# A change to a kernel

A Trainium2 kernel in raw Bass. Each change is traced through the code before it is run; then its result is given, and at the end why.

## The inputs

From the reference program:

~~~python
D_MODEL = 1024
BATCH = 1
SEQ = 512
DEPTH = 1
DEC_BATCH = 8
DEC_SEQ = 4
PAST_LEN = 1024
PAGE_SIZE = 128
HEAD_DIM = 64
CONV_CH = D_MODEL // 4
WINDOWS = (128, 512, 2048)
DILATIONS = (1, 4, 16)
N_DIL_GROUPS = len(WINDOWS)
HEADS_PER_GROUP = (D_MODEL - CONV_CH) // (N_DIL_GROUPS * HEAD_DIM)
N_ATTN_HEADS = N_DIL_GROUPS * HEADS_PER_GROUP
ATTN_WIDTH = N_ATTN_HEADS * HEAD_DIM
N_STEPS = WINDOWS[0] // DILATIONS[0]
N_KEYS = N_STEPS + 1
BLK = 128
CONV_K = 3
N_BUCKETS = 32
MAX_DISTANCE = WINDOWS[-1]
N_EXPERTS = 64
TOP_K = 8
N_ROUTE_GROUPS = 8
TOPK_GROUPS = 4
D_EXPERT = D_MODEL // 4
ROUTED_SCALE = 2.5
MOE_CHUNK = 512
RMS_EPS = 1e-6
N_PROJ = 3 * ATTN_WIDTH + 3 * CONV_CH
kernel_name = 'hymba_dilated_swa_shortconv_moe_step'
~~~

The reference program's inputs, by name, type and shape:

~~~text
x_prompt: float32 [1, 512, 1024]
x_sample: float32 [8, 4, 1024]
c_prompt: float32 [1, 1024]
c_sample: float32 [8, 1024]
cache_k_w128: float32 [1, 8, 128, 4, 64]
cache_v_w128: float32 [1, 8, 128, 4, 64]
cache_k_w512: float32 [1, 8, 512, 4, 64]
cache_v_w512: float32 [1, 8, 512, 4, 64]
cache_k_w2048: float32 [1, 8, 1024, 4, 64]
cache_v_w2048: float32 [1, 8, 1024, 4, 64]
state_conv: float32 [1, 8, 2, 256]
rel_bias: float32 [32, 12]
norm1_g: float32 [1, 1024]
norm2_g: float32 [1, 1024]
w_ada: float32 [1, 1024, 6144]
b_ada: float32 [1, 6144]
w_in: float32 [1, 1024, 3072]
q_norm_g: float32 [1, 64]
k_norm_g: float32 [1, 64]
conv_w: float32 [1, 3, 256]
w_o: float32 [1, 1024, 1024]
w_router: float32 [1, 1024, 64]
b_router: float32 [1, 64]
w_gate_e: float32 [1, 64, 1024, 256]
w_up_e: float32 [1, 64, 1024, 256]
w_down_e: float32 [1, 64, 256, 1024]
w_gate_s: float32 [1, 1024, 256]
w_up_s: float32 [1, 1024, 256]
w_down_s: float32 [1, 256, 1024]
~~~

## The kernel

This version passes the check below. Parts that the changes do not touch are left out, as marked.

~~~python
from contextlib import ExitStack
import numpy as np
import concourse.bass as bass
from concourse import mybir
F32 = mybir.dt.float32
BF16 = mybir.dt.bfloat16
I32 = mybir.dt.int32
ALU = mybir.AluOpType
ACT = mybir.ActivationFunctionType
AX = mybir.AxisListType.X
P = 128
D = 1024
KD = D // P
SEQ = 512
DIL = 4
PT_ = SEQ // DIL
B = 8
T = 4
NS = B * T
NTOK = SEQ + NS
TILES = 5
SAMPLE = 4
ORDER = [4, 0, 1, 2, 3]
G = 3
H = 4
DH = 64
GW = H * DH
AW = G * GW
CC = 256
NE = 64
FE = 256
NPROJ = 3 * AW + 3 * CC
WB = (128, 512, 1024)
DILS = (1, 4, 16)
STEPS = 128
NEG = -1.0e30
EPS = 1e-6
SEC = 6 * D
ADA_W = 256
ADA_N = SEC // ADA_W
ADA_1 = 2 * D // ADA_W
PJ_W = 384
WO_W = (384, 384, 256)
RING = 3
KB = 3
VB = 7
SLOT = KD * PJ_W
NVEC = 9
VL = 2 * P
KEYS = (128, 128, 64)
SEG = tuple(k + NS for k in KEYS)
SOFF = (0, SEG[0], SEG[0] + SEG[1])
SW = sum(SEG)
HROW = D + NE
TR = NTOK + P
ET = 3
ROLES = 4
QUART = NE // ROLES
CAPS = (160, 96, 64, 64)
UNIT = 64
ITERS = 2 * QUART
FAR = 1024.0
PLACES = ((0, 0, 128, 0), (1, 128, 96, 0), (0, 224, 32, 128), (2, 256, 64, 0), (3, 320, 64, 0))
BLOCKS = (((0, 0, 128),), ((1, 0, 32), (1, 32, 64), (1, 64, 96), (0, 96, 128)), ((2, 0, 64), (3, 64, 128)))
PARTS = (((0, 0, 128, 0),), ((1, 0, 96, 1), (0, 96, 128, 3)), ((2, 0, 64, 2), (3, 64, 128, 4)))
def bucket(dist):
    if dist < 16:
        return dist
    large = 16 + int(np.float32(np.log(np.float32(dist) / np.float32(16))) / np.float32(np.log(2048 / 16))
                     * np.float32(16))
    return min(large, 31)
CST = {}
# ... lines 73 to 78 left out
CSTW = _off
def constants():
    c = np.zeros((P, CSTW), np.float32)
    def put(name, a):
        o, w = CST[name]
        c[:, o:o + w] = a
# ... lines 85 to 158 left out
KSEG = (((0, 0, 256), (1, 256, 384)), ((1, 0, 128), (2, 128, 384)))
def row_writes():
    out, total, sample_q = [], [0, 0, 0], 0
    for z in range(20):
        sample = ORDER[z % 5] == SAMPLE
        if z < 10:
            sample_q += 16 * sample
            out.append(("q", sample_q) if sample else (None, 0))
        else:
            total[z % 3] += 16 if sample else 32
            out.append((z % 3, total[z % 3]))
    return out, total
KN_OUT, KOUT = row_writes()
WIDE = [(g, b) for g in (1, 2) for b in range(B)]
VUNITS = [WIDE[0]]
# ... lines 174 to 176 left out
SPV = []
for _g, _b in VUNITS:
    SPV.append((SPV[-1] if SPV else 0) + (T if _g else 1))
FIRST_COPIES = 8
COPY_ROWS = (32, 128, 256)
COPY_UNITS = (2, 5)
COPY_STEPS = range(4, 18, 2)
CONV = (14, 16)
def pj_done(z):
    return z + 1 + 3 * min(z // 5 + 1, 6)
def wo_done(u):
    return u + 1 + 3 * (u // 5 + 1)
YB = (0, 1, 4, 5)
# ... lines 190 to 205 left out
def build(nc, a, out):
    (y_p, y_s, kp0, vp0, kp1, vp1, kp2, vp2, conv_p, ks0, vs0, ks1, vs1, ks2, vs2, conv_s) = out
    k_prompt, v_prompt, k_sample, v_sample = (kp0, kp1, kp2), (vp0, vp1, vp2), (ks0, ks1, ks2), (vs0, vs1, vs2)
    k_cache = (a["cache_k_w128"], a["cache_k_w512"], a["cache_k_w2048"])
    v_cache = (a["cache_v_w128"], a["cache_v_w512"], a["cache_v_w2048"])
    mods_d = nc.dram_tensor("mods_d", [1 + B, SEC], F32, kind="Internal").ap()
    new_d = nc.dram_tensor("new_d", [3, NS, AW], F32, kind="Internal").ap()
    bias_d = nc.dram_tensor("bias_d", [G * H, NVEC * VL], F32, kind="Internal").ap()
    h2_d = nc.dram_tensor("h2_d", [TR, HROW], F32, kind="Internal").ap()
    y_d = nc.dram_tensor("y_d", [TR, D], F32, kind="Internal").ap()
    w_ada = a["w_ada"].rearrange("z (k p) n -> p (z k) n", p=P)
    w_in = a["w_in"].rearrange("z (k p) n -> p (z k) n", p=P)
    w_o = a["w_o"].rearrange("z (k p) n -> p (z k) n", p=P)
    xp = a["x_prompt"].rearrange("z (l r) d -> (z r) l d", r=DIL)
    xs = a["x_sample"].rearrange("b t d -> (b t) d")
    yp = y_p.rearrange("z (l r) d -> (z r) l d", r=DIL)
    ys = y_s.rearrange("b t d -> (b t) d")
    with ExitStack() as ctx:
        mem = ctx.enter_context(nc.sbuf_tensor("mem", [P, 53100], F32))
        top = [0]
        def take(n):
            top[0] += n
            assert top[0] <= 53100, top[0]
            return top[0] - n
        def at(off, *dims, parts=P):
            n = int(np.prod(dims))
            v = mem[0:parts, off:off + n]
            if len(dims) == 2:
                v = v.rearrange("p (a b) -> p a b", a=dims[0])
            elif len(dims) == 3:
                v = v.rearrange("p (a b c) -> p a b c", a=dims[0], b=dims[1])
            return v
        def tensor(*dims, parts=P):
            return at(take(int(np.prod(dims))), *dims, parts=parts)
        def sem(name):
            return ctx.enter_context(nc.semaphore(name))
# ... lines 242 to 247 left out
        m_smp = take(7 * D)
        m_att = take(3072)
        m_cv = take(3204)
        ring = [at(m_ring + SLOT * i, SLOT) for i in range(RING)]
# ... lines 252 to 286 left out
        cst = tensor(CSTW)
        def const(name, parts=P, w=None):
            o, width = CST[name]
            return cst[0:parts, o:o + (w or width)]
# ... lines 291 to 315 left out
        RW = TILES * NE
# ... lines 317 to 322 left out
        zero = at(m_mod, HROW)
# ... lines 324 to 336 left out
        yo = [at(m_cv + D * i, D) for i in range(ET)]
        sge = [at(m_vr + FE * i, FE) for i in range(ET)]
        hh = [at(m_vr + FE * (ET + i), FE) for i in range(ET)]
        he = [at(m_kn + HROW + FE * i, 2, P) for i in range(ET)]
        oneh = at(m_smp + 6 * D, TILES * ET * P // 2).bitcast(BF16).rearrange("p (k n) -> p k n", k=TILES)
        m_gu, m_dn = (m_hT, m_smp, m_ring, m_ring + 4 * D), (m_smp + 4 * D, m_mod, m_mod + 2 * D, m_qk)
        wgu = [at(m, 2, KD, FE) for m in m_gu]
        wdn = [at(m, 2, D) for m in m_dn]
        yf = [at(m_ring + D * i, D) for i in range(TILES)]
        meta = tensor(P + 8, parts=1).bitcast(I32)
        slotb = tensor(8).bitcast(BF16)
        ix, ixm, ixs = (tensor(n).bitcast(I32) for n in (ET, ET, 5))
        imt = tensor(2, ET)
        gcol = [tensor(1) for _ in range(ET)]
        pb = [ctx.enter_context(nc.psum_tensor(f"pb{i}", [P, 512], F32)) for i in range(8)]
        s_cst, s_tables, s_in, s_x = sem("s_cst"), sem("s_tables"), sem("s_in"), sem("s_x")
        s_ring = [sem(f"s_ring{i}") for i in range(2 * RING)]
        s_set, s_csig, s_cs = sem("s_set"), sem("s_csig"), sem("s_cs")
        s_cT = sem("s_cT")
# ... lines 356 to 380 left out
        s_ss2, s_var2, s_sd2, s_h2, s_h2p, s_h2T = (sem(n) for n in (
            "s_ss2", "s_var2", "s_sd2", "s_h2", "s_h2p", "s_h2T"))
        s_h2w = [sem(f"s_h2w{i}") for i in range(2)]
        s_yw = [sem(f"s_yw{i}") for i in range(2)]
        s_lg, s_rz, s_sc, s_su, s_sg, s_hs, s_sd_, s_ysh, s_M, s_G, s_gw, s_rT, s_meta = (
            sem(n) for n in ("s_lg", "s_rz", "s_sc", "s_su", "s_sg", "s_hs", "s_sd_", "s_ysh", "s_M", "s_G", "s_gw",
                             "s_rT", "s_meta"))
        s_route, s_pick = sem("s_route"), sem("s_pick")
        s_zw, s_g2 = sem("s_zw"), sem("s_g2")
        s_oneh, s_im, s_ix, s_ixm, s_ixs, s_tp, s_xa, s_xd, s_gc, s_gu, s_si, s_hm, s_th, s_ht, s_dn, s_ya, s_yd, s_sca = (
            sem(n) for n in ("s_oneh", "s_im", "s_ix", "s_ixm", "s_ixs", "s_tp", "s_xa", "s_xd", "s_gc", "s_gu", "s_si",
                             "s_hm", "s_th", "s_ht", "s_dn", "s_ya", "s_yd", "s_sca"))
        s_ga = [sem(f"s_ga{i}") for i in range(ET)]
        s_w0, s_w1, s_w23 = sem("s_w0"), sem("s_w1"), sem("s_w23")
        s_wgu, s_wdn = (s_w0, s_w1, s_w23, s_w23), [sem(f"s_wdn{i}") for i in range(2)]
        s_lrow, s_all, s_yf, s_fin, s_yout = sem("s_lrow"), sem("s_all"), [sem(f"s_yf{i}") for i in range(TILES)], sem("s_fin"), sem("s_yout")
        block = ctx.enter_context(nc.Block())
        items, slots_of = ring_items()
        def scale_of(i):
            return {1: "norm1_g", 4: "norm2_g"}.get(ADA_W * i // D)
        def previous_in_slot(n):
            same = [m for m in range(n) if slots_of[m] == slots_of[n]]
            return same[-1] if same else None
        landed = []
        for n, (kind, i) in enumerate(items):
# ... lines 406 to 408 left out
        def ada_row(n, q):
            return ring[slots_of[n]][0:1 + B, KD * ADA_W + ADA_W * q:KD * ADA_W + ADA_W * (q + 1)]
        copies = []
        for caches, dsts in ((k_cache, k_sample), (v_cache, v_sample)):
            for g in range(G):
                per = (B, 2, 1)[g]
                for b in range(0, B, per):
                    dst = dsts[g][0, b:b + per].rearrange("b w h d -> b (w h d)")[:, 0:(WB[g] - T) * GW]
                    src = caches[g][0, b:b + per].rearrange("b w h d -> b (w h d)")[:, T * GW:]
                    copies.append((dst.rearrange("b (x n) -> x b n", x=COPY_ROWS[g]),
                                   src.rearrange("b (x n) -> x b n", x=COPY_ROWS[g])))
        def ring_uses(kind, i):
            return items.index((kind, i))
        def ada_after(c):
            return (1, 3) if c < 6 else (0, 1)
        def tok(j):
            return slice(P * j, P * j + (NS if j == SAMPLE else P))
        def nt(j):
            return NS if j == SAMPLE else P
        def chunked(row):
            return row.rearrange("p (k q) -> p k q", k=KD)
        def strided(row):
            return row.rearrange("p (q k) -> p k q", k=KD)
        def sc_row(n):
            return n // B, n % B
        def evac_count(z):
            return (s_pjq, z + 1) if z < 20 else (s_pjv, z - 19) if z < 34 else (s_cmul, z - 33)
        @block.sync
        def _(eng):
# ... lines 438 to 442 left out
            for n, (kind, i) in enumerate(items):
# ... lines 444 to 452 left out
                if kind == "ada":
# ... lines 454 to 459 left out
                    for q, col in enumerate(cols):
                        eng.dma_start(ada_row(n, q), col.to_broadcast([1 + B, ADA_W])).then_inc(s_ring[slots_of[n]], 16)
                elif kind == "proj":
                    dst = slot.rearrange("p (k n) -> p k n", k=KD)
# ... lines 464 to 478 left out
            for j, tt in enumerate(ORDER):
                eng.wait_ge(s_h2, j + 1)
                eng.dma_start(h2_d[tok(tt), 0:D], h2_row[j % 2][0:nt(tt), :]).then_inc(s_h2w[j % 2], 16)
            eng.wait_ge(s_G, 1)
            for tt in range(TILES):
                eng.dma_start(h2_d[tok(tt), D:HROW], r_g[0:nt(tt), NE * tt:NE * (tt + 1)]).then_inc(s_gw, 16)
            def expert(c, i):
                at_ = bass.ds(ITERS * c + i, 1) if not isinstance(i, int) else slice(ITERS * c, ITERS * c + 1)
                return eng.value_load(meta[0:1, at_], min_val=0, max_val=NE - 1)
            def load_gu(c, e):
                for q, name in ((0, "w_gate_e"), (1, "w_up_e")):
                    eng.dma_start(wgu[c][:, q], a[name][0, bass.ds(e, 1)].rearrange("e (p k) f -> p (e k) f", p=P)
                                  ).then_inc(s_wgu[c], 16)
            def load_dn(c, e):
                eng.dma_start(wdn[c], a["w_down_e"][0, bass.ds(e, 1)].rearrange("e (p k) n -> p (e k) n", p=P)
                              ).then_inc(s_wdn[c // 2], 16)
            eng.wait_ge(s_meta, 1)
            first = [expert(c, 0) for c in range(ROLES)]
            load_gu(0, first[0])
            load_gu(1, first[1])
            load_dn(0, first[0])
            eng.wait_ge(s_zw, 16)
            eng.wait_ge(s_sca, 16)
            load_dn(1, first[1])
            eng.wait_ge(s_su, 4)
            load_gu(2, first[2])
            load_dn(2, first[2])
            load_dn(3, first[3])
            eng.wait_ge(s_sd_, 2 * TILES)
            load_gu(3, first[3])
            eng.wait_ge(s_meta, 2)
            groups = eng.value_load(meta[0:1, P:P + 1], min_val=QUART, max_val=ITERS - 2)
            with eng.Fori(1, groups) as i:
                own = [expert(c, i) for c in range(ROLES)]
                eng.wait_ge(s_gu, 3 * i - 1)
                load_gu(0, own[0])
                load_gu(1, own[1])
                eng.wait_ge(s_dn, 6 * i - 2)
                load_dn(0, own[0])
                load_dn(1, own[1])
                eng.wait_ge(s_gu, 3 * i)
                load_gu(2, own[2])
                load_gu(3, own[3])
                eng.wait_ge(s_dn, 6 * i)
                load_dn(2, own[2])
                load_dn(3, own[3])
            eng.wait_ge(s_all, 1)
            for tt in ORDER:
                eng.dma_start(yf[tt][0:nt(tt), :], y_d[tok(tt), :]).then_inc(s_yf[tt], 16)
            for j, tt in enumerate(ORDER):
                eng.wait_ge(s_fin, j + 1)
                eng.dma_start(ys if tt == SAMPLE else yp[tt], yf[tt][0:nt(tt), :]).then_inc(s_yout, 16)
            eng.wait_ge(s_caches, 16 * len(copies))
            eng.wait_ge(s_newrows, 16 * 6)
            eng.wait_ge(s_yout, 16 * TILES)
        @block.gpsimd
        def _(eng):
            eng.memset(relb[:], 1.0).then_inc(s_set, 1)
            eng.dma_start(ohp[:], a["k_ohp"]).then_inc(s_tables, 16)
# ... lines 538 to 546 left out
            def mod_out(i):
                eng.wait_ge(s_mrow, i + 1)
                eng.dma_start(mods_d[:, ADA_W * i:ADA_W * (i + 1)], mrow[:, i % 4, :]).then_inc(s_modw[i % 4], 16)
            def bcast(dst, sec, sample):
                src = mods_d[1:1 + B, D * sec:D * (sec + 1)] if sample else mods_d[0:1, D * sec:D * (sec + 1)]
                if sample:
                    for t in range(T):
                        yield dst[t:NS:T, :], src
                else:
                    yield dst, src.to_broadcast([P, D])
# ... lines 557 to 578 left out
            def bias_table(h):
                for g, v0, nv in ((0, 0, 7), (1, 7, 1), (2, 8, 1)):
                    src = bass.AP(tensor=bias_d.tensor, offset=((g * H + h) * NVEC + v0) * VL,
                                  ap=[[1, P], [VL, nv], [1, P]])
                    eng.dma_start(tb[h % 2][:, v0:v0 + nv, :], src).then_inc(s_tb[h % 2], 16)
            bias_table(0)
            bias_table(1)
            def values(n):
                g, b = VUNITS[n]
                if n >= VB:
                    eng.wait_ge(s_spv, SPV[n - VB])
                w = KEYS[g]
                rows = v_cache[g][0, b].rearrange("(l r) h d -> l (r h d)", r=DILS[g])
                eng.dma_start(v_buf[n % VB][0:w, 0:(GW if g == 0 else D)], rows[0:w, 0:(GW if g == 0 else D)]
                              ).then_inc(s_vb[n % VB], 16)
# ... lines 594 to 607 left out
            for i, sec in ((0, 2), (1, 4), (2, 3)):
                for s in (1, 0):
                    for dst, src in bcast(m2[s][i], sec, s == 1):
                        eng.dma_start(dst, src).then_inc(s_m2 if i else s_g1, 16)
            eng.dma_start(wr[:], a["w_router"].rearrange("z (p k) e -> p (z k) e", p=P)).then_inc(s_wr, 16)
            eng.wait_ge(s_add, 16)
            eng.memset(zero[:], 0.0).then_inc(s_set, 1)
            eng.wait_ge(s_set, 2)
            eng.dma_start(h2_d[NTOK:TR, :], zero[:]).then_inc(s_zw, 16)
            eng.dma_start(y_d[NTOK:TR, :], zero[:, 0:D]).then_inc(s_sca, 16)
            eng.wait_ge(s_x1, 15)
            eng.wait_ge(s_ss2, TILES)
            for dst, src in bcast(g2[0], 5, False):
                eng.dma_start(dst, src).then_inc(s_g2, 16)
            eng.wait_ge(s_zw, 16)
            for i in range(2):
                eng.wait_ge(s_h2w[i], 16 * (3 - i))
            eng.wait_ge(s_gw, 16 * TILES)
            for t in range(ET):
                eng.memset(xg[t][:], 0.0).then_inc(s_set, 1)
            eng.wait_ge(s_set, 2 + ET)
            def gather(t):
                eng.indirect_dma_start(out=xg[t][:], out_offset=None, in_=h2_d,
                                       in_offset=bass.IndirectOffsetOnAxis(ap=ix[:, t:t + 1], axis=0),
                                       bounds_check=NTOK - 1, oob_is_err=False).then_inc(s_ga[t], 16)
            def scatter(t, lo, hi, col):
                eng.indirect_dma_start(out=y_d, out_offset=bass.IndirectOffsetOnAxis(ap=ixs[0:hi - lo, col:col + 1], axis=0),
                                       in_=yo[t][lo:hi, :], in_offset=None, compute_op=ALU.add).then_inc(s_sca, 16)
            eng.wait_ge(s_ix, 1)
            for t in range(ET):
                gather(t)
            eng.wait_ge(s_ix, 2)
            for t in range(ET):
                eng.wait_ge(s_tp, 2 * t + 2)
                eng.wait_ge(s_gc, t + 1)
                gather(t)
            for dst, src in bcast(g2[1], 5, True):
                eng.dma_start(dst, src).then_inc(s_g2, 16)
            for i in range(2):
                eng.wait_ge(s_yw[i], 16 * (3 - i))
            eng.wait_ge(s_meta, 2)
            groups = eng.value_load(meta[0:1, P:P + 1], min_val=QUART, max_val=ITERS - 2)
            added, copied = eng.alloc_register("added"), eng.alloc_register("copied")
            eng.reg_mov(added, 16)
            eng.reg_mov(copied, ET + 1)
            with eng.Fori(0, groups) as i:
                def add_tile(t):
                    eng.wait_ge(s_ya, 3 * i + t + 2)
                    eng.wait_ge(s_yd, 3 * i + t + 2)
                    for c, lo, hi, col in PARTS[t]:
                        eng.wait_ge(s_sca, added)
                        eng.reg_add(added, added, 16)
                        scatter(t, lo, hi, col)
                eng.wait_ge(s_ixs, 5 * i + 5)
                add_tile(0)
                add_tile(1)
                eng.wait_ge(s_ix, i + 3)
                for t in range(ET):
                    eng.wait_ge(s_tp, 6 * i + 2 * t + 8)
                    eng.wait_ge(s_gc, copied)
                    eng.reg_add(copied, copied, 1)
                    gather(t)
                add_tile(2)
            eng.wait_ge(s_sca, 80 * groups + 16)
            for t in range(ET):
                eng.wait_ge(s_ga[t], 16 * groups + 32)
            eng.nop().then_inc(s_all, 1)
        @block.scalar
        def _(eng):
            eng.wait_ge(s_in, 16 * 4)
            eng.activation(csig[:], crow[:], ACT.Sigmoid).then_inc(s_csig, 1)
            eng.wait_ge(s_cT, 2)
            eng.activation(cT[:], pb[6][:, 0:72], ACT.Copy).then_inc(s_csig, 1)
            eng.activation(t19[:].rearrange("p a b -> p (a b)"), pb[6][:, 192:230], ACT.Copy).then_inc(s_csig, 1)
            for i in range(ADA_1):
# ... lines 683 to 688 left out
                if 0 <= j < TILES:
# ... lines 690 to 694 left out
                    eng.activation(junk[0:nt(j), :], x_t[0:nt(j), j, :], ACT.Square,
                                   accum_out=ss1[0:nt(j), j:j + 1]).then_inc(s_ss1, 1)
            eng.wait_ge(s_var1, 2)
            eng.activation(rs1, ss1, ACT.Sqrt).then_inc(s_sd1, 1)
# ... lines 699 to 709 left out
            for j, tt in enumerate(ORDER):
                for half in range(2):
                    eng.wait_ge(s_hTp, 2 * j + half + 1)
                    n = nt(tt)
                    eng.activation(hT[:, 4 * half:4 * half + 4, tok(tt)],
# ... lines 715 to 733 left out
            for c in range(8):
                for j, tt in enumerate(ORDER if c < 6 else range(3)):
# ... lines 736 to 752 left out
                    elif z < 34:
                        eng.wait_ge(s_pj, pj_done(z))
                        dst = (uT, gT)[(z - 30) // 2][:, z % 2, :]
                        eng.activation(dst[:, 0:SEQ], pb[z % 2][:, :], ACT.Copy)
                        eng.activation(dst[:, SEQ:NTOK], pb[2 + z % 2][:, 0:NS], ACT.Copy).then_inc(s_pjv, 1)
                    if 1 <= z <= 20:
                        if z == 1:
# ... lines 760 to 783 left out
            for u in range(18):
                if u in COPY_STEPS:
                    eng.dma_start(*copies[copied + COPY_STEPS.index(u)]).then_inc(s_caches, 16)
                if u < 16:
                    eng.wait_ge(s_mx, u + 1)
# ... lines 789 to 817 left out
            for hh in range(2):
                o = pb[7][DH * hh:DH * (hh + 1), 0:384].rearrange("p (q s n) -> p s q n", q=6, s=2)[:, hh]
                eng.activation(catT[DH * hh:DH * (hh + 1), 0:6, SEQ:NTOK], o, ACT.Copy).then_inc(s_sO, 1)
            for i in range(3):
                eng.wait_ge(s_kout[i], KOUT[i])
# ... lines 823 to 830 left out
            for j, tt in enumerate(ORDER):
# ... lines 832 to 834 left out
                eng.activation(junk[0:nt(tt), :], x_t[0:nt(tt), tt, :], ACT.Square,
                               accum_out=ss2[0:nt(tt), tt:tt + 1]).then_inc(s_ss2, 1)
                eng.wait_ge(s_var2, j + 1)
                eng.activation(rs2[0:nt(tt), tt:tt + 1], ss2[0:nt(tt), tt:tt + 1], ACT.Sqrt).then_inc(s_sd2, 1)
            eng.wait_ge(s_rz, 1)
            def sigmoid(j):
                tt = ORDER[j]
                eng.wait_ge(s_lg, j + 1)
                eng.activation(r_sc[0:nt(tt), NE * tt:NE * (tt + 1)], pb[4 + j % 2][0:nt(tt), 0:NE], ACT.Sigmoid
                               ).then_inc(s_sc, 1)
            for j, tt in enumerate(ORDER):
                n = nt(tt)
                for half in range(2):
                    eng.wait_ge(s_h2p, 2 * j + half + 1)
                    eng.activation(h2T[:, 4 * half:4 * half + 4, tok(tt)],
                                   pb[2 + half][:, 0:4 * n].rearrange("p (k n) -> p k n", k=4),
# ... lines 851 to 854 left out
            for f in range(2):
# ... lines 856 to 860 left out
                eng.activation(sg[:, f, 0:SEQ], pb[4 * f][:, :], ACT.Silu)
                eng.activation(sg[:, f, SEQ:NTOK], pb[4 * f + 2][:, 0:NS], ACT.Silu).then_inc(s_sg, 1)
            for j, tt in enumerate(ORDER):
                if j >= 2:
# ... lines 865 to 870 left out
                eng.wait_ge(s_ysh, 2 * j + 2)
                eng.dma_start(y_d[tok(tt), :], y_row[j % 2][0:nt(tt), :]).then_inc(s_yw[j % 2], 16)
            def x_evac(t, i):
                eng.wait_ge(s_tp, 6 * i + 2 * t + 1)
                eng.activation(xT[t][:, 0:4, :], pb[4][:, :].rearrange("p (k n) -> p k n", k=4), ACT.Copy
                               ).then_inc(s_xa, 1)
            for t in range(ET):
                x_evac(t, 0)
            eng.nop().then_inc(s_ya, 1)
            for i in range(2):
                eng.wait_ge(s_yw[i], 16 * (3 - i))
            eng.wait_ge(s_meta, 2)
            groups = eng.value_load(meta[0:1, P:P + 1], min_val=QUART, max_val=ITERS - 2)
            with eng.Fori(0, groups) as i:
                def gate(t):
                    eng.wait_ge(s_gu, 3 * i + t + 1)
                    eng.activation(sge[t], pb[t % 2][:, 0:FE], ACT.Silu).then_inc(s_si, 1)
                def h_evac(t):
                    eng.wait_ge(s_th, 3 * i + t + 1)
                    eng.activation(he[t], pb[6 + t % 2][:, 0:2 * P].rearrange("p (f n) -> p f n", f=2), ACT.Copy
                                   ).then_inc(s_ht, 1)
                def y_evac(t):
                    eng.wait_ge(s_dn, 6 * i + 2 * t + 1)
                    eng.activation(yo[t][:, 0:512], pb[2][:, :], ACT.Copy).then_inc(s_ya, 1)
                gate(0)
                h_evac(0)
                gate(1)
                eng.wait_ge(s_ixs, 5 * i + 5)
                h_evac(1)
                y_evac(0)
                y_evac(1)
                gate(2)
                for t in range(ET):
                    x_evac(t, i + 1)
                h_evac(2)
                y_evac(2)
        @block.tensor
        def _(eng):
            ident, flip = const("ident"), const("flip")
            def turn(dst, src, parts):
                return eng.transpose(dst, src, ident[0:parts, 0:parts])
            def ring_in(n):
                eng.wait_ge(s_ring[slots_of[n]], landed[n])
            eng.wait_ge(s_cst, 16)
            eng.wait_ge(s_cs, 1)
# ... lines 916 to 920 left out
            def ada(i):
                n = ring_uses("ada", i)
                ring_in(n)
                w = ring[slots_of[n]][:, 0:KD * ADA_W].rearrange("p (k n) -> p k n", k=KD)
                if i >= 2:
                    eng.wait_ge(s_mrow, i - 1)
                for k in range(KD):
                    q = 32 * (k % 4)
                    mm = eng.matmul(pb[4 + i % 2][q:q + 1 + B, 0:ADA_W], lhsT=cT[:, 9 * k:9 * k + 9], rhs=w[:, k, :],
                                    start=(k < 4), stop=(k >= KD - 4))
                    if k >= KD - 4:
                        mm.then_inc(s_ada, 1)
            def to_tokens(i):
                eng.wait_ge(s_mrow, i + 1)
                if i >= 2:
                    eng.wait_ge(s_m1, i - 1)
                each = const("each", parts=1 + B)
                eng.matmul(pb[6 + i % 2][:, 0:ADA_W], lhsT=each[:, 0:P], rhs=mrow[:, i % 4, :], start=True, stop=True)
                eng.matmul(pb[6 + i % 2][0:NS, ADA_W:2 * ADA_W], lhsT=each[:, P:P + NS], rhs=mrow[:, i % 4, :],
                           start=True, stop=True).then_inc(s_each, 1)
# ... lines 941 to 967 left out
            for j, tt in enumerate(ORDER):
                n = nt(tt)
                eng.wait_ge(s_h, j + 1)
                for k in range(KD):
# ... lines 972 to 974 left out
                    if k % 4 == 3:
                        mm.then_inc(s_hTp, 1)
            def quarters(bank, width, xT, w, done):
                for k in range(KD):
                    c0 = NS * (k % 4)
                    mm = eng.matmul(bank[c0:c0 + NS, 0:width], lhsT=xT[:, k, tok(SAMPLE)], rhs=w[:, k, :],
                                    start=(k < 4), stop=(k >= KD - 4))
                    if k >= KD - 4:
                        mm.then_inc(done, 1)
            def qk_turn(z):
                tt = ORDER[z % 5]
# ... lines 986 to 1046 left out
            def wide_values(m):
                g, b = WIDE[m]
                n = VUNITS.index(WIDE[m])
                eng.wait_ge(s_vb[n % VB], 16 * (n // VB + 1))
                if m >= 2:
                    eng.wait_ge(s_mask, m - 1)
                for t in range(T):
                    pr = spT[0:KEYS[g], g, :].rearrange("p (x t) -> p t x", t=T)[:, t]
                    eng.matmul(pb[2 * (m % 2) + 1][NS * t:NS * (t + 1), GW:2 * GW], lhsT=pr,
                               rhs=v_buf[n % VB][0:KEYS[g], GW * t:GW * (t + 1)], start=True, stop=True
                               ).then_inc(s_spv, 1)
            def fold_values(m):
                g, b = WIDE[m]
                eng.wait_ge(s_mask, m + 1)
                for hp in range(2):
                    q = 2 * g + hp
                    o = pb[7][:, 64 * q:64 * (q + 1)].rearrange("p (s n) -> p s n", s=2)
                    mm = eng.matmul(o[:, :, T * b:T * (b + 1)], lhsT=vmul[m % 2][:, P * hp:P * (hp + 1)],
                                    rhs=fold[:, b], start=False, stop=(m == len(WIDE) - 1), skip_group_check=True)
                mm.then_inc(s_fold, 1)
# ... lines 1067 to 1156 left out
            def router(j):
                tt = ORDER[j]
                eng.wait_ge(s_h2T, 2 * j + 2)
                if j >= 2:
                    eng.wait_ge(s_sc, j - 1)
                for k in range(KD):
                    mm = eng.matmul(pb[4 + j % 2][0:nt(tt), 0:NE], lhsT=h2T[:, k, tok(tt)], rhs=wr[:, k, :],
                                    start=(k == 0), stop=(k == KD - 1))
                mm.then_inc(s_lg, 1)
# ... lines 1166 to 1199 left out
            def served(lo, hi):
                at_ = NE if lo == 0 else 0
                eng.matmul(pb[3][at_:at_ + 1, P:P + NE], lhsT=const("iotacol", parts=NE), rhs=e_pick[:, lo:hi],
                           start=True, stop=True).then_inc(s_route, 1)
            def places():
                eng.wait_ge(s_rT, 1)
                for k in range(TILES):
                    to = pb[2][:, P * k:P * (k + 1)] if k < 4 else pb[6][:, 0:P]
                    eng.matmul(to, lhsT=rT[:, P * k:P * (k + 1)], rhs=e_pick, start=True, stop=False)
                    mm = eng.matmul(to, lhsT=ones[0:NE, :], rhs=e_from, start=False, stop=True)
                mm.then_inc(s_route, 1)
# ... lines 1211 to 1233 left out
            def shared_down(u):
                tt, half = ORDER[u // 2], u % 2
                if u >= 4:
                    eng.wait_ge(s_ysh, u - 3)
                for f in range(2):
                    mm = eng.matmul(pb[YB[u % 4]][0:nt(tt), :], lhsT=hs[:, f, tok(tt)], rhs=wd[:, f, 512 * half:512 * half + 512],
                                    start=(f == 0), stop=(f == 1))
                mm.then_inc(s_sd_, 1)
            def slots(i):
                eng.wait_ge(s_oneh, i + 1)
                for t in range(ET):
                    for k in range(TILES):
                        mm = eng.matmul(pb[7][:, 2 * P + 3 * t:2 * P + 3 * t + 3], lhsT=oneh[:, k, P * t:P * (t + 1)],
                                        rhs=slotb[:, 3 * k:3 * k + 3], start=(k == 0), stop=(k == TILES - 1))
                mm.then_inc(s_im, 1)
# ... lines 1249 to 1260 left out
            def x_turn(t, i):
                eng.wait_ge(s_ga[t], 16 * i + 16)
                for k in range(KD):
                    mm = turn(pb[4 + k // 4][:, P * (k % 4):P * (k % 4 + 1)], xg[t][:, P * k:P * (k + 1)], P)
                    if k % 4 == 3:
                        mm.then_inc(s_tp, 1)
# ... lines 1267 to 1274 left out
                def gate_up(t, ks):
                    for k in ks:
                        for c, lo, hi in BLOCKS[t]:
                            mm = eng.matmul(pb[t % 2][lo:hi, :].rearrange("p (q f) -> p q f", q=2),
                                            lhsT=xT[t][:, k, lo:hi], rhs=wgu[c][:, :, k, :],
                                            start=(k == 0), stop=(k == KD - 1))
                    if k == KD - 1:
                        mm.then_inc(s_gu, 1)
                def x_ready(t):
                    eng.wait_ge(s_xa, 3 * i + t + 1)
                    eng.wait_ge(s_xd, 3 * i + t + 1)
                def h_turn(t):
                    eng.wait_ge(s_hm, 3 * i + t + 1)
                    for f in range(2):
                        mm = turn(pb[6 + t % 2][:, P * f:P * (f + 1)], hh[t][:, P * f:P * (f + 1)], P)
                    mm.then_inc(s_th, 1)
                def down(t, half):
                    eng.wait_ge((s_ya, s_yd)[half], 3 * i + t + 1)
                    for f in range(2):
                        for c, lo, hi in BLOCKS[t]:
                            mm = eng.matmul(pb[2 + half][lo:hi, :], lhsT=he[t][:, f, lo:hi],
                                            rhs=wdn[c][:, f, 512 * half:512 * half + 512], start=(f == 0), stop=(f == 1))
                    mm.then_inc(s_dn, 1)
# ... lines 1298 to 1329 left out
        def _(eng):
            links = [0]
            def link(ins):
                links[0] += 1
                ins.then_inc(s_link, 1)
                eng.wait_ge(s_link, links[0])
# ... lines 1336 to 1393 left out
            def add_parts(bank, width):
                link(eng.tensor_copy(part[:, 0:width], bank[0:NS, 0:width]))
                for c0 in (NS, 2 * NS, 3 * NS):
                    last = eng.tensor_tensor(part[:, 0:width], bank[c0:c0 + NS, 0:width], part[:, 0:width], ALU.add)
                    if c0 < 3 * NS:
                        link(last)
                return last
# ... lines 1401 to 1480 left out
            link(eng.reciprocal(srz, szs))
            eng.tensor_scalar(sp[:], sp[:], srz, None, ALU.mult).then_inc(s_smx, 1)
            def norm(u):
                i = u % 2
                eng.wait_ge(s_ex, u + 1)
                link(eng.reciprocal(rz[:, i:i + 1], zs[:, i:i + 1]))
                eng.tensor_scalar(sc_t[i][:], sc_t[i][:], rz[:, i:i + 1], None, ALU.mult).then_inc(s_P, 1)
            def mask(m):
                if m >= 2:
                    eng.wait_ge(s_fold, m - 1)
                eng.tensor_tensor(vmul[m % 2], pb[2 * (m % 2) + 1][:, GW:2 * GW], headmask, ALU.mult).then_inc(s_mask, 1)
# ... lines 1492 to 1518 left out
            def inverse_rms(j):
                tt = ORDER[j]
                n = nt(tt)
                eng.wait_ge(s_ss2, j + 1)
                eng.tensor_scalar(ss2[0:n, tt:tt + 1], ss2[0:n, tt:tt + 1], 1.0 / D, EPS, ALU.mult, ALU.add
                                  ).then_inc(s_var2, 1)
                eng.wait_ge(s_sd2, j + 1)
                link(eng.reciprocal(rs2[0:n, tt:tt + 1], rs2[0:n, tt:tt + 1]))
                if j == 0:
                    eng.wait_ge(s_m2, 16 * 2 * (T + 1))
            def second_norm(j):
                tt = ORDER[j]
                n, s = nt(tt), int(tt == SAMPLE)
                if j >= 2:
                    eng.wait_ge(s_h2p, 2 * j - 2)
                    eng.wait_ge(s_h2w[j % 2], 16 * (j // 2))
                row = chunked(h2_row[j % 2][0:n, :])
                link(eng.scalar_tensor_tensor(out=row, in0=strided(x_t[0:n, tt, :]), scalar=rs2[0:n, tt:tt + 1],
                                              in1=strided(m2[s][1][0:n, :]), op0=ALU.mult, op1=ALU.mult))
                eng.tensor_tensor(row, row, strided(m2[s][2][0:n, :]), ALU.add).then_inc(s_h2, 1)
# ... lines 1539 to 1567 left out
            def r3(v):
                return v.rearrange("p (k n) -> p k n", k=TILES)
# ... lines 1570 to 1578 left out
            def r4(v):
                return v.rearrange("p (k g h) -> p k g h", k=TILES, g=8)
# ... lines 1581 to 1599 left out
            def shared_mul(f):
                eng.wait_ge(s_su, 2 * f + 2)
                eng.wait_ge(s_sg, f + 1)
                eng.tensor_tensor(hs[:, f, 0:SEQ], pb[4 * f + 1][:, :], sg[:, f, 0:SEQ], ALU.mult)
                eng.tensor_tensor(hs[:, f, SEQ:NTOK], pb[4 * f + 3][:, 0:NS], sg[:, f, SEQ:NTOK], ALU.mult
                                  ).then_inc(s_hs, 1)
# ... lines 1606 to 1621 left out
            eng.memset(e_from, 0.0)
            eng.tensor_scalar(e_pick[:, 0:NE], iota[:, 0:NE], e_rank, None, ALU.is_equal).then_inc(s_pick, 1)
            eng.tensor_scalar(e_c1, e_rank, QUART - 0.5, float(CAPS[0] - CAPS[1]), ALU.is_lt, ALU.mult)
            link(eng.tensor_scalar(e_c2, e_rank, 2 * QUART - 0.5, float(CAPS[1] - CAPS[2]), ALU.is_lt, ALU.mult))
# ... lines 1626 to 1657 left out
                def by_role(v):
                    return v.rearrange("p k (c n) -> p k c n", c=ROLES)
# ... lines 1660 to 1662 left out
            def one_hot(i):
                for c, lo, n, p0 in PLACES:
                    at_ = bass.ds(ITERS * c + i, 1) if not isinstance(i, int) else slice(ITERS * c + i, ITERS * c + i + 1)
                    last = eng.tensor_tensor(oneh[:, :, lo:lo + n], pos[:, :, at_].to_broadcast([P, TILES, n]),
                                             const("place")[:, p0:p0 + n].unsqueeze(1).to_broadcast([P, TILES, n]),
                                             ALU.is_equal)
                last.then_inc(s_oneh, 1)
            def link_rows(ins, count):
                ins.then_inc(s_lrow, 1)
                eng.wait_ge(s_lrow, count)
            def rows(i):
                eng.wait_ge(s_im, i + 1)
                got = pb[7][:, 2 * P:2 * P + 3 * ET].rearrange("p (t n) -> p t n", n=3)
                link_rows(eng.tensor_scalar(imt[:, 0, :], got[:, :, 2], const("negdummy"), const("dummy"), ALU.mult,
                                            ALU.add), 2 * i + 1)
                link_rows(eng.tensor_tensor(imt[:, 1, :], imt[:, 0, :], got[:, :, 0], ALU.add), 2 * i + 2)
                eng.tensor_tensor(ix, imt[:, 1, :], got[:, :, 1], ALU.add).then_inc(s_ix, 1)
            def keep_rows(i):
                eng.wait_ge(s_ix, i + 1)
                for t in range(ET):
                    eng.wait_ge(s_ga[t], 16 * i + 16)
                eng.tensor_copy(ixm, ix).then_inc(s_ixm, 1)
                eng.wait_ge(s_ixm, i + 1)
            def x_evac(t, i):
                eng.wait_ge(s_tp, 6 * i + 2 * t + 2)
                eng.tensor_copy(xT[t][:, 4:8, :], pb[5][:, :].rearrange("p (k n) -> p k n", k=4)).then_inc(s_xd, 1)
                eng.wait_ge(s_ga[t], 16 * i + 16)
                for c, lo, hi, _ in PARTS[t]:
                    at_ = bass.ds(ITERS * c + i, 1) if not isinstance(i, int) else slice(ITERS * c, ITERS * c + 1)
                    e = eng.value_load(meta[0:1, at_], min_val=0, max_val=NE - 1)
                    last = eng.tensor_copy(gcol[t][lo:hi, :], xg[t][lo:hi, bass.ds(e + D, 1)])
                last.then_inc(s_gc, 1)
            eng.wait_ge(s_meta, 2)
            one_hot(0)
# ... lines 1697 to 1701 left out
            rows(1)
            eng.nop().then_inc(s_yd, 1)
            for i in range(2):
                eng.wait_ge(s_yw[i], 16 * (3 - i))
            groups = eng.value_load(meta[0:1, P:P + 1], min_val=QUART, max_val=ITERS - 2)
            with eng.Fori(0, groups) as i:
                def gated(t):
                    eng.wait_ge(s_gu, 3 * i + t + 1)
                    eng.wait_ge(s_si, 3 * i + t + 1)
                    eng.wait_ge(s_gc, 3 * i + t + 1)
                    def pairs(v):
                        return v.rearrange("p (f k) -> p f k", k=2)
                    eng.scalar_tensor_tensor(out=hh[t].rearrange("p (k f) -> p f k", k=2), in0=pairs(pb[t % 2][:, FE:2 * FE]),
                                             scalar=gcol[t], in1=pairs(sge[t]), op0=ALU.mult, op1=ALU.mult
                                             ).then_inc(s_hm, 1)
                def y_evac(t):
                    eng.wait_ge(s_dn, 6 * i + 2 * t + 2)
                    eng.tensor_copy(yo[t][:, 512:D], pb[3][:, :]).then_inc(s_yd, 1)
                eng.wait_ge(s_im, i + 2)
                one_hot(i + 2)
                gated(0)
                gated(1)
                eng.wait_ge(s_sca, 80 * i + 16)
                eng.wait_ge(s_ixm, i + 1)
                for t in range(ET):
                    for c, lo, hi, col in PARTS[t]:
                        eng.tensor_copy(ixs[0:hi - lo, col:col + 1], ixm[lo:hi, t:t + 1]).then_inc(s_ixs, 1)
                y_evac(0)
                y_evac(1)
                gated(2)
                for t in range(ET):
                    x_evac(t, i + 1)
                keep_rows(i + 1)
                rows(i + 2)
                y_evac(2)
            eng.wait_ge(s_g2, 16 * (T + 1))
            for j, tt in enumerate(ORDER):
                n, s = nt(tt), int(tt == SAMPLE)
                eng.wait_ge(s_yf[tt], 16)
                link(eng.tensor_tensor(yf[tt][0:n, :], yf[tt][0:n, :], g2[s][0:n, :], ALU.mult))
                eng.tensor_tensor(yf[tt][0:n, :], yf[tt][0:n, :], x_t[0:n, tt, :], ALU.add).then_inc(s_fin, 1)
_OUTS = ([(1, SEQ, D), (B, T, D)] + [(1, 1, min(w, SEQ), H, DH) for w in (128, 128, 512, 512, 2048, 2048)]
         + [(1, 1, 2, CC)] + [(1, B, min(w, 1024), H, DH) for w in (128, 128, 512, 512, 2048, 2048)]
         + [(1, B, 2, CC)])
def kernel(**inputs):
    import concourse.bacc as bacc
    from concourse.bass_utils import run_bass_kernel_spmd
    nc = bacc.Bacc("TRN2", target_bir_lowering=False, num_devices=1)
# ... lines 1750 to 1753 left out
    for n, x in arrays.items():
        feeds[f"in_{n}"] = x
        aps[n] = nc.dram_tensor(f"in_{n}", x.shape, mybir.dt.from_np(x.dtype), kind="ExternalInput").ap()
    outs = [nc.dram_tensor(f"out_{i}", s, F32, kind="ExternalOutput").ap() for i, s in enumerate(_OUTS)]
# ... lines 1758 to 1761 left out
~~~

## The check

Each version is built for the chip and then run in the instruction-level simulator with its race detector on. The run must end, and the outputs must be finite and agree with the reference within bounds. A version can fail by a data race, a semaphore race, a deadlock, NaN or inf, wrong values, a read of memory that it has not written, or a refusal by the build. The simulator fills memory that was never written with NaN and refuses most reads of bytes that still belong to an earlier tile. The race detector takes semaphore waits and drains, with what follows from them, as order. Queue order serves between TensorE's matmuls and transposes, except in the row-tile case below; on another engine it does not order a compute instruction's write after an earlier compute instruction's read, whatever the distance. It also counts as data races, when nothing orders them, two engines on one PSUM bank and 32-partition quadrant, reads included; two matmuls from different row tiles of one tiling mode into one bank and quadrant; and two Pool instructions in which different Q7 cores both read or both write the same 16 partitions, the cores being counted from each operand's start partition. A wait on an engine's compute instruction covers its earlier compute instructions. Most reads of SBUF or PSUM bytes last written under another tensor's name are refused, padding included.

## Change 1, to the kernel above

~~~diff
--- before.py
+++ after.py
@@ -53,6 +53,7 @@
 SW = sum(SEG)
 HROW = D + NE
 TR = NTOK + P
+ZW = -(-TR // P)
 ET = 3
 ROLES = 4
 QUART = NE // ROLES
@@ -213,6 +214,7 @@
     bias_d = nc.dram_tensor("bias_d", [G * H, NVEC * VL], F32, kind="Internal").ap()
     h2_d = nc.dram_tensor("h2_d", [TR, HROW], F32, kind="Internal").ap()
     y_d = nc.dram_tensor("y_d", [TR, D], F32, kind="Internal").ap()
+    z_d = nc.dram_tensor("z_d", [TR, D], F32, kind="Internal").ap()
     w_ada = a["w_ada"].rearrange("z (k p) n -> p (z k) n", p=P)
     w_in = a["w_in"].rearrange("z (k p) n -> p (z k) n", p=P)
     w_o = a["w_o"].rearrange("z (k p) n -> p (z k) n", p=P)
@@ -343,6 +345,7 @@
         wgu = [at(m, 2, KD, FE) for m in m_gu]
         wdn = [at(m, 2, D) for m in m_dn]
         yf = [at(m_ring + D * i, D) for i in range(TILES)]
+        zf = [at(m_smp + D * i, D) for i in range(TILES)]
         meta = tensor(P + 8, parts=1).bitcast(I32)
         slotb = tensor(8).bitcast(BF16)
         ix, ixm, ixs = (tensor(n).bitcast(I32) for n in (ET, ET, 5))
@@ -387,9 +390,9 @@
                              "s_rT", "s_meta"))
         s_route, s_pick = sem("s_route"), sem("s_pick")
         s_zw, s_g2 = sem("s_zw"), sem("s_g2")
-        s_oneh, s_im, s_ix, s_ixm, s_ixs, s_tp, s_xa, s_xd, s_gc, s_gu, s_si, s_hm, s_th, s_ht, s_dn, s_ya, s_yd, s_sca = (
+        s_oneh, s_im, s_ix, s_ixm, s_ixs, s_tp, s_xa, s_xd, s_gc, s_gu, s_si, s_hm, s_th, s_ht, s_dn, s_ya, s_yd, s_sca, s_scb = (
             sem(n) for n in ("s_oneh", "s_im", "s_ix", "s_ixm", "s_ixs", "s_tp", "s_xa", "s_xd", "s_gc", "s_gu", "s_si",
-                             "s_hm", "s_th", "s_ht", "s_dn", "s_ya", "s_yd", "s_sca"))
+                             "s_hm", "s_th", "s_ht", "s_dn", "s_ya", "s_yd", "s_sca", "s_scb"))
         s_ga = [sem(f"s_ga{i}") for i in range(ET)]
         s_w0, s_w1, s_w23 = sem("s_w0"), sem("s_w1"), sem("s_w23")
         s_wgu, s_wdn = (s_w0, s_w1, s_w23, s_w23), [sem(f"s_wdn{i}") for i in range(2)]
@@ -498,7 +501,8 @@
             load_gu(1, first[1])
             load_dn(0, first[0])
             eng.wait_ge(s_zw, 16)
-            eng.wait_ge(s_sca, 16)
+            eng.wait_ge(s_sca, 32)
+            eng.wait_ge(s_scb, 16 * ZW)
             load_dn(1, first[1])
             eng.wait_ge(s_su, 4)
             load_gu(2, first[2])
@@ -525,6 +529,7 @@
             eng.wait_ge(s_all, 1)
             for tt in ORDER:
                 eng.dma_start(yf[tt][0:nt(tt), :], y_d[tok(tt), :]).then_inc(s_yf[tt], 16)
+                eng.dma_start(zf[tt][0:nt(tt), :], z_d[tok(tt), :]).then_inc(s_yf[tt], 16)
             for j, tt in enumerate(ORDER):
                 eng.wait_ge(s_fin, j + 1)
                 eng.dma_start(ys if tt == SAMPLE else yp[tt], yf[tt][0:nt(tt), :]).then_inc(s_yout, 16)
@@ -614,7 +619,11 @@
             eng.memset(zero[:], 0.0).then_inc(s_set, 1)
             eng.wait_ge(s_set, 2)
             eng.dma_start(h2_d[NTOK:TR, :], zero[:]).then_inc(s_zw, 16)
-            eng.dma_start(y_d[NTOK:TR, :], zero[:, 0:D]).then_inc(s_sca, 16)
+            for half in range(2):
+                eng.dma_start(y_d[NTOK:TR, 512 * half:512 * half + 512], zero[:, 0:512]).then_inc(s_sca, 16)
+            for r0 in range(0, TR, P):
+                n = min(P, TR - r0)
+                eng.dma_start(z_d[r0:r0 + n, :], zero[0:n, 0:D]).then_inc(s_scb, 16)
             eng.wait_ge(s_x1, 15)
             eng.wait_ge(s_ss2, TILES)
             for dst, src in bcast(g2[0], 5, False):
@@ -630,9 +639,9 @@
                 eng.indirect_dma_start(out=xg[t][:], out_offset=None, in_=h2_d,
                                        in_offset=bass.IndirectOffsetOnAxis(ap=ix[:, t:t + 1], axis=0),
                                        bounds_check=NTOK - 1, oob_is_err=False).then_inc(s_ga[t], 16)
-            def scatter(t, lo, hi, col):
-                eng.indirect_dma_start(out=y_d, out_offset=bass.IndirectOffsetOnAxis(ap=ixs[0:hi - lo, col:col + 1], axis=0),
-                                       in_=yo[t][lo:hi, :], in_offset=None, compute_op=ALU.add).then_inc(s_sca, 16)
+            def scatter(to, done, t, lo, hi, col):
+                eng.indirect_dma_start(out=to, out_offset=bass.IndirectOffsetOnAxis(ap=ixs[0:hi - lo, col:col + 1], axis=0),
+                                       in_=yo[t][lo:hi, :], in_offset=None, compute_op=ALU.add).then_inc(done, 16)
             eng.wait_ge(s_ix, 1)
             for t in range(ET):
                 gather(t)
@@ -647,28 +656,41 @@
                 eng.wait_ge(s_yw[i], 16 * (3 - i))
             eng.wait_ge(s_meta, 2)
             groups = eng.value_load(meta[0:1, P:P + 1], min_val=QUART, max_val=ITERS - 2)
-            added, copied = eng.alloc_register("added"), eng.alloc_register("copied")
-            eng.reg_mov(added, 16)
+            added, also, copied = (eng.alloc_register(n) for n in ("added", "also", "copied"))
+            eng.reg_mov(added, 32)
+            eng.reg_mov(also, 16 * ZW)
             eng.reg_mov(copied, ET + 1)
             with eng.Fori(0, groups) as i:
-                def add_tile(t):
+                def rows_ready(t):
                     eng.wait_ge(s_ya, 3 * i + t + 2)
                     eng.wait_ge(s_yd, 3 * i + t + 2)
-                    for c, lo, hi, col in PARTS[t]:
-                        eng.wait_ge(s_sca, added)
-                        eng.reg_add(added, added, 16)
-                        scatter(t, lo, hi, col)
-                eng.wait_ge(s_ixs, 5 * i + 5)
-                add_tile(0)
-                add_tile(1)
+                (first, (second, third), (fourth, fifth)) = PARTS
+                eng.wait_ge(s_ixs, 5 * i + 3)
+                rows_ready(0)
+                eng.wait_ge(s_sca, added)
+                eng.reg_add(added, added, 32)
+                scatter(y_d, s_sca, 0, *first[0][1:])
+                rows_ready(1)
+                eng.wait_ge(s_scb, also)
+                eng.reg_add(also, also, 16)
+                scatter(z_d, s_scb, 1, *second[1:])
+                scatter(y_d, s_sca, 1, *third[1:])
                 eng.wait_ge(s_ix, i + 3)
                 for t in range(ET):
                     eng.wait_ge(s_tp, 6 * i + 2 * t + 8)
                     eng.wait_ge(s_gc, copied)
                     eng.reg_add(copied, copied, 1)
                     gather(t)
-                add_tile(2)
-            eng.wait_ge(s_sca, 80 * groups + 16)
+                eng.wait_ge(s_ixs, 5 * i + 5)
+                rows_ready(2)
+                eng.wait_ge(s_sca, added)
+                eng.reg_add(added, added, 16)
+                scatter(y_d, s_sca, 2, *fourth[1:])
+                eng.wait_ge(s_scb, also)
+                eng.reg_add(also, also, 16)
+                scatter(z_d, s_scb, 2, *fifth[1:])
+            eng.wait_ge(s_sca, 48 * groups + 32)
+            eng.wait_ge(s_scb, 32 * groups + 16 * ZW)
             for t in range(ET):
                 eng.wait_ge(s_ga[t], 16 * groups + 32)
             eng.nop().then_inc(s_all, 1)
@@ -895,14 +917,15 @@
                 gate(0)
                 h_evac(0)
                 gate(1)
-                eng.wait_ge(s_ixs, 5 * i + 5)
                 h_evac(1)
+                eng.wait_ge(s_ixs, 5 * i + 3)
                 y_evac(0)
                 y_evac(1)
                 gate(2)
                 for t in range(ET):
                     x_evac(t, i + 1)
                 h_evac(2)
+                eng.wait_ge(s_ixs, 5 * i + 5)
                 y_evac(2)
         @block.tensor
         def _(eng):
@@ -1721,23 +1744,31 @@
                 one_hot(i + 2)
                 gated(0)
                 gated(1)
-                eng.wait_ge(s_sca, 80 * i + 16)
-                eng.wait_ge(s_ixm, i + 1)
-                for t in range(ET):
+                def places_of(t):
                     for c, lo, hi, col in PARTS[t]:
                         eng.tensor_copy(ixs[0:hi - lo, col:col + 1], ixm[lo:hi, t:t + 1]).then_inc(s_ixs, 1)
+                eng.wait_ge(s_ixm, i + 1)
+                eng.wait_ge(s_sca, 48 * i + 16)
+                eng.wait_ge(s_scb, 32 * i + 16 * ZW - 16)
+                places_of(0)
+                places_of(1)
                 y_evac(0)
                 y_evac(1)
                 gated(2)
                 for t in range(ET):
                     x_evac(t, i + 1)
+                eng.wait_ge(s_sca, 48 * i + 32)
+                eng.wait_ge(s_scb, 32 * i + 16 * ZW)
+                places_of(2)
+                eng.wait_ge(s_ixs, 5 * i + 5)
                 keep_rows(i + 1)
                 rows(i + 2)
                 y_evac(2)
             eng.wait_ge(s_g2, 16 * (T + 1))
             for j, tt in enumerate(ORDER):
                 n, s = nt(tt), int(tt == SAMPLE)
-                eng.wait_ge(s_yf[tt], 16)
+                eng.wait_ge(s_yf[tt], 32)
+                link(eng.tensor_tensor(yf[tt][0:n, :], yf[tt][0:n, :], zf[tt][0:n, :], ALU.add))
                 link(eng.tensor_tensor(yf[tt][0:n, :], yf[tt][0:n, :], g2[s][0:n, :], ALU.mult))
                 eng.tensor_tensor(yf[tt][0:n, :], yf[tt][0:n, :], x_t[0:n, tt, :], ALU.add).then_inc(s_fin, 1)
 _OUTS = ([(1, SEQ, D), (B, T, D)] + [(1, 1, min(w, SEQ), H, DH) for w in (128, 128, 512, 512, 2048, 2048)]
~~~

### Trace

1. The hunks, in order.
 - Constants: `ZW = -(-TR // P)`. TR = 544 + 128 = 672, so ZW = 6.
 - DRAM: new `z_d` [672, 1024].
 - SBUF: `zf[0..4]` at `m_smp + D * i`, five rows of 1024 words.
 - Semaphore `s_scb`.
 - Sync: `load_dn(1, ...)` now waits `s_sca` 32 and `s_scb` 96. The tail also loads `zf` from `z_d` on `s_yf[tt]`.
 - Pool prologue: the y_d padding is zeroed by two DMAs and z_d by six.
 - Pool loop: `scatter` takes a target and a semaphore. Roles 0 and 2 go to y_d, roles 1 and 3 to z_d.
 - Scalar: the `s_ixs` wait splits into 5i+3 and 5i+5.
 - Vector: `places_of` splits the `ixs` writes, with new waits. The tail adds `zf`.

2. Zero sources. `zero` is HROW = 1088 words at `m_mod`, and `wdn[1]` is also at `m_mod`. Could the load of `wdn[1]` overwrite it while a zero DMA still reads? Sync waits `s_zw` 16, `s_sca` 32 and `s_scb` 96, which are the full counts of 1, 2 and 6 DMAs. No scatter can have added to them yet, since Pool's first scatters themselves wait for 32 and 96. This closes.

3. z_d initialisation. `range(0, 672, 128)` gives 0, 128, ..., 640, with a last piece of 32 rows. Every row is zeroed. The first z_d scatter follows `eng.wait_ge(s_scb, also)` with also = 96. No NaN enters there. For y_d, token rows come from the shared-expert writes (`s_yw` waits remain) and padding comes from the halves, columns 0–511 and 512–1023.

4. `zf` space. It covers m_smp + 0 to 5D, inside the 7D of `take(7 * D)`. It overlays `wgu[1]` (4D) and part of `wdn[0]` (4D to 6D), while `oneh` starts at 6D. Sync issues these loads after `s_all`, which follows the last `s_ya`/`s_yd`. Those follow the last `s_dn`, and matmuls complete in program order, so the weights have been read. Vector's `eng.wait_ge(s_yf[tt], 32)` is the full count of two DMAs, and the added tensor_tensor is linked. This closes.

5. Counts on `s_sca`. It starts at 32. Iteration i: Pool waits 32+48i and issues first (+16) and third (+16). It then waits 64+48i and issues fourth (+16), ending at 80+48i = 32+48(i+1). The tail wait `48 * groups + 32` agrees. On `s_scb`: 96+32i, second, 112+32i, fifth, 128+32i. The tail `32 * groups + 96` agrees.

6. `ixs` and `yo` reuse for i ≥ 1. Vector's `s_sca >= 48i+16` equals 32+48(i-1)+32, so first and third of i-1 have finished. `s_scb >= 32i+80` means second of i-1 has finished. Columns 0, 1 and 3 are then free. `48i+32` and `32i+96` cover fourth and fifth, freeing columns 2 and 4. Scalar's 5i+3 precedes writes of `yo[0]` and `yo[1]`, and 5i+5 precedes `yo[2]`. `keep_rows(i+1)` overwrites `ixm` only after Vector's own wait on `s_ixs` 5i+5. A middle trip, i = 8: 400 and 336, then 416 and 352, all as issued by iteration 7. This closes for i ≥ 1.

7. Trip i = 0 of those same waits: `eng.wait_ge(s_sca, 48 * i + 16)` is 16, and `eng.wait_ge(s_scb, 32 * i + 16 * ZW - 16)` is 80. Which increments meet them? `s_sca` has two zero DMAs, issued one after the other with no wait between, worth 32 together. `s_scb` has six, worth 96. The Trainium skill's DMA page states that when two DMAs in flight share a semaphore, engine completions of the later one can fill the count for the earlier one, and that completion is not FIFO per issuing engine. So 16 can be reached by the first half, the second half or a mixture, and 80 by any mixture of six.

8. Is Vector already ordered after all zero DMAs by another path? Before these waits it passes `s_gu` 2, `s_si` 2 and `s_gc` 2 through `gated(0)` and `gated(1)`. These tiles use roles 0 and 1, whose gate/up loads Sync issues before its own `s_sca`/`s_scb` waits. `s_si` 2 follows Scalar's `h_evac(0)`, hence `h_turn(0)`, which needs no down weights. The gathers wait `s_zw`, not `s_sca` or `s_scb`. Tensor's loop order (1298–1329) is left out. In the old code the i = 0 wait of 16 was the full count of a single DMA. The wait may be ambiguous, although nothing written after it at i = 0 needs the zeroing finished.

9. The concurrent scatters on y_d. `eng.reg_add(added, added, 32)` lets third issue without waiting for first. Both serve role 0: first is tile 0 partitions 0–127, third is tile 1 partitions 96–127. Are their destination rows disjoint? Real tokens should be, belonging to different slots of one expert. Empty slots take `const("dummy")`, a per-partition scalar in `rows`. Its values are left out (constants), but the scalar operand depends only on the partition, so partition 127 of tile 0 and partition 127 of tile 1 get the same dummy row. When a role-0 expert has fewer than 128 tokens, slot 127 and slot 159 are both empty, and both scatters accumulate on that row. With 544 tokens, 8 choices and 64 experts the mean is 68, so such a trip is very likely.

10. Does anything order them? Third follows `rows_ready(1)` and `s_scb`, neither of which includes first's completion. The Trainium skill says an accumulate reads its destination and writes it later, with nothing holding the bytes between, even on the same ring. This is an unordered pair on DRAM. The values lost lie in padding rows, which are never stored, so the outputs themselves would stay right.

11. Deadlock. Pool's `s_ix >= i+3` needs Vector's `rows(i+2)`, after `places_of(2)`, whose waits are counts from iteration i-1. Fourth and fifth come after that and wait on `s_ixs` 5i+5, already given. Scalar's `y_evac(2)` waits the same count, while Vector reaches it through `x_evac`, which does not need Scalar's `y_evac(2)`. No cycle appears.

12. Weighing. Two possible faults remain: the iteration-0 Vector waits of 16 out of 32 and 80 out of 96, and the unordered accumulates of first and third on y_d. The first is reached before any scatter, depends on no routing data and fits the check's semaphore race. The second comes later in the loop and would show as a data race. The forecast is a semaphore race at Vector's first `s_sca`/`s_scb` waits, with the DRAM race close behind.

Verdict before the run: it fails with a semaphore race (chance of passing: 21 in 100).

### Result

The version failed with a data race.

~~~text
RaceCondition: Single-core race (core 0)
READ(y_d) without proper synchronization with prior op WRITE(y_d) that updates s_sca to 144, but this READ only waited on s_sca >= 128. Both are SDMA packets (numbered per (queue, engine) ring, over the whole run, in the order their producers registered them): prior is packet #161 on SWDGE queue 0 (qPoolDynamic) engine 15; current is packet #163 on SWDGE queue 0 (qPoolDynamic) engine 15: same ring (engine 15), but no packet from #161 up to (not including) #163 carries DMB, and a bit on the later packet itself orders nothing before it. Remedy: DMB on the earlier packet (or one between them) if  [cut]
Prior Instruction I-675 :  PL DMACopy out=[dt.float32@y_d_set:[[1024, 672], [1, 1024]]] in=[dt.float32@mem_set+40192:[[53100, 128], [1, 1024]], dt.int32@mem_set+52971:[[53100, 128], [1, 1]], R[Pool_last_index_673]] queue=qPoolDynamic mode=Copy oob_is_err=True cce_op=AluOpType.add single_packet=False ant_dge_precooked=False  update:S[s_sca]+=16
Current Instruction I-687 :  PL DMACopy out=[dt.float32@y_d_set:[[1024, 672], [1, 1024]]] in=[dt.float32@mem_set+5138816:[[53100, 32], [1, 1024]], dt.int32@mem_set+52974:[[53100, 32], [1, 1]], R[Pool_last_index_685]] queue=qPoolDynamic mode=Copy oob_is_err=True cce_op=AluOpType.add single_packet=False ant_dge_precooked=False  update:S[s_sca]+=16
~~~

## Trying a fix

Steps 9 and 10 found this. I-675 is first, the prior, raising s_sca to 144 at i = 2; I-687 is third, on 32 partitions, having waited only for 128. The line adding 32 to added omitted its wait. The message's remedy is cut; third needs first's full count.

~~~diff
--- before.py
+++ after.py
@@ -669,5 +669,5 @@
                 rows_ready(0)
                 eng.wait_ge(s_sca, added)
-                eng.reg_add(added, added, 32)
+                eng.reg_add(added, added, 16)
                 scatter(y_d, s_sca, 0, *first[0][1:])
                 rows_ready(1)
@@ -675,4 +675,6 @@
                 eng.reg_add(also, also, 16)
                 scatter(z_d, s_scb, 1, *second[1:])
+                eng.wait_ge(s_sca, added)
+                eng.reg_add(added, added, 16)
                 scatter(y_d, s_sca, 1, *third[1:])
                 eng.wait_ge(s_ix, i + 3)
~~~

Third now waits for 48i + 48, the full count through first, and fourth still waits for 48i + 64, so every pair on y_d is ordered. Second, on z_d, still overlaps first. The totals do not change, and first needs nothing issued after it, so no deadlock is added. The remaining risk is the trip 0 wait on Vector, 16 of 32 and 80 of 96; the run reached trip 2 without naming it, which makes it less likely. Chance of passing: 77 in 100.

The patched version passed the check.

The run confirms that ordering third after first clears the report and that the totals still close; the patched version was not run on a chip. It cures the fault and keeps `z_d`. Given up is the overlap of first with third, and the gathers queued behind third now wait for first too. The trip 0 waits on Vector stay as they were.

## Why change 1 failed

The rule is the Trainium skill's DMA page: nothing holds an accumulate's bytes between its read and its write, so the earlier DMA's semaphore must be waited for. Before the change, `add_tile` waited on `s_sca` before each scatter. A chip could lose an addition; if the shared row is padding, as is likely, the stored outputs would not change, but the dummy values are not printed (not run).

The trace in hindsight. Steps 9 and 10 reached the cause; step 12 ranked it wrongly: "The first is reached before any scatter, depends on no routing data and fits the check's semaphore race." It assumed that step 7's waits of 16 and 80 would be refused. The reported trip 2 comes after trip 0 had run those waits, and the patched version passes with them unchanged, so the checker did not object. Why it did not is not shown.

Step 8 had already written that "nothing written after it at i = 0 needs the zeroing finished". At trip 0 no scatter has used `ixs`, so those two waits protect no access. The accumulate pair had two conflicting accesses, a page rule against it and no wait, and deserved first rank. Step 9's mean of 68 is over all 64 experts, not over those of role 0, which `e_rank` selects. Trips 0 and 1 ran the same pair unreported, which fits role-0 experts that filled slot 127, though the counts are not printed.

To carry over. When a change lets an accumulating DMA be in flight together with another DMA to the same tensor, check whether any indices, padding or dummy ones included, can name the same row.
